# A change to a kernel

A Trainium2 kernel in raw Bass. Each change is traced through the code before it is run; then its result is given, and at the end why.

## The inputs

From the reference program:

~~~python
D_MODEL = 1024
BATCH = 1
SEQ = 512
DEPTH = 2
N_MIXERS = 2
HEAD_DIM = 128
N_MAIN_HEADS = 12
N_MEM_HEADS = 4
N_MEM = 256
INNER = (N_MAIN_HEADS + N_MEM_HEADS) * HEAD_DIM
MAIN_W = N_MAIN_HEADS * HEAD_DIM
MEM_W = N_MEM_HEADS * HEAD_DIM
RET_KEY_DIM = HEAD_DIM // 2
BLOCK_Q = 128
RET_CHUNK = 128
ROPE_BASE = 10000.0
EPS = 1e-6
NEG = -1e30
FOX_IN = 3 * MAIN_W + N_MAIN_HEADS + MEM_W + INNER
RET_IN = 2 * N_MAIN_HEADS * RET_KEY_DIM + MAIN_W + MEM_W + INNER
N_FOX = len(range(0, DEPTH, N_MIXERS))
N_RET = len(range(1, DEPTH, N_MIXERS))
DEPTH_2 = 1
CHUNK = 64
CONV_A_GROUPS = 8
CONV_A_GROUP_DIM = D_MODEL // 16
CONV_A_DIM = CONV_A_GROUPS * CONV_A_GROUP_DIM
CONV_A_WIDTH = 3
DN_HEADS = 4
DN_HEAD_DIM = D_MODEL // 8
DN_DIM = DN_HEADS * DN_HEAD_DIM
DN_CONV_WIDTH = 4
MIX_DIM = CONV_A_DIM + DN_DIM
IN_PROJ_DIM = 3 * CONV_A_DIM + 4 * DN_DIM + 2 * DN_HEADS
N_GROUPS = 4
EXPERTS_PER_GROUP = 8
N_EXPERTS = N_GROUPS * EXPERTS_PER_GROUP
TOP_K = 2
def setup_inputs(seed=0):
    out = dict(first_inputs(seed))
    for name, value in second_inputs(seed + 1).items():
        if name != "x":
            out[name + "_2"] = value
    return out
def setup_inputs(seed=0):
    import zlib
    import numpy as np
    out = dict(_drawn_inputs(seed))
    spreads = {}
    factors = {'mem_norm_g': 6.966}
    for name, (base, spread) in spreads.items():
        noise = np.random.default_rng([zlib.crc32(name.encode()), seed]).standard_normal(out[name].shape)
        drawn = base * np.exp(spread * noise) if base else spread * noise
        out[name] = __import__('jax').numpy.asarray(drawn.astype(out[name].dtype))
    for name, factor in factors.items():
        out[name] = (out[name] * factor).astype(out[name].dtype)
    return out
~~~

## The kernel

This version passes the check below. Parts that the changes do not touch are left out, as marked.

~~~python
import concourse.bass as bass
from concourse import mybir
from contextlib import ExitStack
F32 = mybir.dt.float32
F32R = mybir.dt.float32r
I32 = mybir.dt.int32
ALU = mybir.AluOpType
ACT = mybir.ActivationFunctionType
AX = mybir.AxisListType
P = 128
S = 512
D = 1024
NT = S // P
KD = D // P
# ... lines 15 to 28 left out
PANEL = 2048
RAW, SPLIT = 2, 3
NG, EPG = 4, 8
NE = NG * EPG
# ... lines 33 to 39 left out
NPAIR = NE // 2
# ... lines 41 to 125 left out
def panel_weights(pn, g):
# ... lines 127 to 153 left out
    return [[w[k * P:(k + 1) * P, c:c + width] for c in cols] for k in range(KD)]
# ... lines 155 to 157 left out
def program(nc, A, out):
# ... lines 159 to 211 left out
    with ExitStack() as ctx:
        top = [16512]
        def at(name, shape, dt=F32, offset=None):
            size = 4
            for n in shape[1:]:
                size *= n
            if offset is None:
                offset = top[0]
                top[0] += (size + 31) // 32 * 32
            t = nc.alloc_sbuf_tensor_at(name, shape, dt, offset=offset)
            return t, offset
        cst, _ = at("cst", [P, C_END])
        x, _ = at("x", [P, NT, D])
        gbc, o_gbc = at("gbc", [P, D])
        rope, _ = at("rope", [P, 2, S], offset=o_gbc)
        wn_raw, _ = at("wn_raw", [P, KD, N_END])
        wn_hi, _ = at("wn_hi", [P, KD, N_END], F32R)
        wn_lo, _ = at("wn_lo", [P, KD, N_END], F32R)
        st_, _ = at("stats", [P, 256])
        w_hi, o_w = at("w_hi", [P, SPLIT, PANEL], F32R)
        w_lo, _ = at("w_lo", [P, SPLIT, PANEL], F32R)
        w_raw, _ = at("w_raw", [P, RAW, PANEL])
        hT_hi, o_hT = at("hT_hi", [P, KD, S], F32R)
        hT_lo, _ = at("hT_lo", [P, KD, S], F32R)
        aux, o_aux = at("aux", [P, 2, 2, S])
        gbx, _ = at("gbx", [P, D], offset=o_aux)
        junk, _ = at("junk", [P, D], offset=o_hT + 24576)
        qT, o_q = at("qT", [P, 2, 2, S])
        kT, _ = at("kT", [P, 2, 2, S])
        v, _ = at("v", [P, 2, NT, 256])
        mT_hi, _ = at("mT_hi", [P, KD, NM], F32R, offset=o_q)
        mT_lo, _ = at("mT_lo", [P, KD, NM], F32R, offset=o_q + 4 * KD * NM)
        zs, o_z = at("zs", [P, 2, 2, S])
        kvS, _ = at("kvS", [P, 2 * NMEM * NM], offset=o_z)
        oT_hi, _ = at("oT_hi", [P, 2, 2, S], F32R)
        oT_lo, _ = at("oT_lo", [P, 2, 2, S], F32R)
        kmT, _ = at("kmT", [P, NMEM, NM])
        vm, _ = at("vm", [P, 2, MEM_W])
        sc1, _ = at("sc1", [P, 4 * NM], offset=top[0] - 8192)
        sc1_b, _ = at("sc1_b", [P, NM], offset=top[0] - 4096)
        sc, o_s = at("sc", [P, 2, S])
        pT, _ = at("pT", [P, 2, S])
        og, _ = at("og", [P, S])
        tz, _ = at("tz", [P, S])
        assert top[0] + 2048 <= nc.sbuf_usable_end
        negc, _ = at("negc", [NMAIN, S], offset=top[0])
        xn, _ = at("xn", [P, 2, D], offset=o_s)
        sq, o_sq = at("sq", [P, S], offset=o_s + 4096)
        rt, _ = at("rt", [P, S], offset=top[0])
        gbr = aux[:].rearrange("p a b s -> p (a b) s")
        gq, _ = at("gq", [P, 4, S], offset=o_q)
        gk, _ = at("gk", [P, 4, S], offset=o_q + 8192)
        gv, _ = at("gv", [P, 4, S], offset=o_q + 16384)
        gz, _ = at("gz", [P, 4, S], offset=o_q + 24576)
        ya_hi, _ = at("ya_hi", [P, 4, S], F32R, offset=o_q + 32768)
        ya_lo, _ = at("ya_lo", [P, 4, S], F32R, offset=o_q + 40960)
        o_f = o_q + 49152
        hb, _ = at("hb", [P, 2, S], offset=o_f)
        sg, _ = at("sg", [P, 2, 520], offset=o_f + 4096)
        tz2, _ = at("tz2", [P, S], offset=o_f + 8256)
        sq2, _ = at("sq2", [P, 4, S], offset=o_f + 10304)
        gT, _ = at("gT", [4, S], offset=o_f)
        vn, _ = at("vn", [P, 4, S], offset=o_f)
        kg, _ = at("kg", [P, 4, S], offset=o_f + 8192)
        kd = gv
        dt_, _ = at("dt", [P, S], offset=o_f + 16384)
        dT, _ = at("dT", [P, S], offset=o_f + 18432)
        dt2, _ = at("dt2", [P, S], offset=o_hT + 16384)
        dT2, _ = at("dT2", [P, S], offset=o_hT + 18432)
        dts, dTs = (dt_, dt2), (dT, dT2)
        bt, _ = at("bt", [P, 2, S], offset=o_gbc)
        bt2, _ = at("bt2", [P, 2, S], offset=o_f + 16384)
        def bt_(n):
            return (bt, bt2)[n % 4 // 2][:, n % 2, :]
        gs, _ = at("gs", [P, 512], offset=top[0])
        toks, _ = at("toks", [P, S], offset=top[0])
        nT, _ = at("nT", [36, S], offset=top[0])
        T_, _ = at("T", [P, 4, S], offset=o_hT)
        TT, _ = at("TT", [P, 4, S], offset=o_hT + 8192)
        U, _ = at("U", [P, 4, S], offset=o_hT + 16384)
        LT, _ = at("LT", [P, 4, S], offset=o_hT + 24576)
        nw, iT, ob = T_, LT, gk
        SS, _ = at("SS", [P, 2, S], offset=o_hT + 16384)
        vnw, _ = at("vnw", [P, 2, S], offset=o_hT + 16384 + 4096)
        yb_hi, _ = at("yb_hi", [P, 4, S], F32R, offset=o_hT)
        yb_lo, _ = at("yb_lo", [P, 4, S], F32R, offset=o_hT + 8192)
        vecs = st_[:, 140:140 + V_END]
        rowc = st_[:, 205:205 + R_END]
# ... lines 300 to 308 stand in the diff
        th, _ = at("th", [P, 2, 256], offset=o_hT)
        sg_, _ = at("msl", [P, 2, 256], offset=o_hT + 2048)
        mid, _ = at("mid", [P, 2, 256], offset=o_hT + 4096)
# ... lines 312 to 319 stand in the diff
            if s < 14:
                return m_a[:, s, :] if s < 6 else m_b[:, s - 6, :]
            return m_c[:, s - 14, :] if s < 16 else m_d[:]
        rb, _ = at("rb", [P, 2048], offset=o_hT)
        rT_hi, _ = at("rT_hi", [P, KD, S], F32R, offset=o_hT + 16384)
        rT_lo, _ = at("rT_lo", [P, KD, S], F32R, offset=o_w + 49152)
        xn_b, _ = at("xn_b", [P, 2, D], offset=o_f)
        junk_r, _ = at("junk_r", [P, D], offset=o_s + 8192)
        def xn_t(n, t):
            return xn[:, t % 2, :] if t < 2 or n != 6 else xn_b[:, t - 2, :]
# ... lines 330 to 333 left out
        oi = 16512 + 4 * C_END + 4 * NT * D + 4 * D
        ti, _ = at("ti", [P, NT], I32, offset=oi)
        di, _ = at("di", [P, 8], I32, offset=oi + 32)
        ix, _ = at("ix", [P, NB, 2], I32, offset=oi + 64)
        ixb = ix[:].bitcast(F32)
        ov, _ = at("ov", [P, NOV + 1], I32, offset=oi + 64 + 8 * NB)
        ix2, _ = at("ix2", [P, NPAIR], I32, offset=oi + 64 + 8 * NB + 4 * (NOV + 1))
        o_tg = oi + 64 + 8 * NB + 4 * (NOV + 1) + 4 * NPAIR
        tg, _ = at("tg", [P, 8, 2], I32, offset=o_tg)
        tgb = tg[:].bitcast(F32)
        ixf, _ = at("ixf", [P, NB], offset=o_tg + 64)
# ... lines 345 to 354 stand in the diff
            fld[name] = rb[:, c0:c0 + NT * n].rearrange("p (t n) -> p t n", t=NT)
            c0 += NT * n
        def col(n):
            nonlocal c0
# ... lines 359 to 387 left out
        PJ = [ctx.enter_context(nc.psum_tensor(f"PJ{i}", [P, D], F32)) for i in range(2)]
        PB = [ctx.enter_context(nc.psum_tensor(f"PB{i}", [P, S], F32)) for i in range(4)]
        PS, PT, PO = PB[0:2], PB[2], PB[3]
        def sem(name):
            return ctx.enter_context(nc.semaphore(name))
# ... lines 393 to 411 left out
        n_xn = sem("n_xn")
# ... lines 413 to 461 left out
        hn_st = [sem("hn_st0"), sem("hn_st1")]
        (r_mm, r_g, r_e, r_E, r_rk, r_dst, r_ov, r_tab, r_sc, r_ix, r_i2, r_set) = [
            sem(n) for n in ("r_mm", "r_g", "r_e", "r_E", "r_rk", "r_dst", "r_ov", "r_tab", "r_sc",
                             "r_ix", "r_i2", "r_set")]
        m_mm, x_tr, x_ca, x_cd = [sem(n) for n in ("m_mm", "x_tr", "x_ca", "x_cd")]
        x_g = [sem("x_g0"), sem("x_g1")]
        h_th, h_sl, h_mid, h_tr, h_cp, y_ev = [sem(n) for n in ("h_th", "h_sl", "h_mid", "h_tr", "h_cp", "y_ev")]
        r_oh, r_hg, r_hc = sem("r_oh"), sem("r_hg"), sem("r_hc")
# ... lines 470 to 503 left out
        def _(sp):
            sp.dma_start(xn[:], A["mem"].rearrange("(t p) d -> p t d", p=P)).then_inc(s_mem, 16)
            sp.dma_start(cst[:, C_ID:C_ID + P], A["cst"][:, C_ID:C_ID + P]).then_inc(s_id, 16)
            kv_back = [n for n, pn in enumerate(panels) if pn["layer"] == 1][0]
            for n, pn in enumerate(panels):
                if n == kv_back:
                    sp.wait_ge(v_done, 16)
                    sp.wait_ge(s_kv, 16)
                    sp.dma_start(kmT[:], A["scr_kv"][:, 0:NMEM * NM].rearrange("p (a b) -> p a b", a=NMEM)
                                 ).then_inc(s_kv, 16)
                    sp.dma_start(vm[:], A["scr_kv"][:, NMEM * NM:].rearrange("p (a b) -> p a b", a=2)
                                 ).then_inc(s_kv, 16)
                if n == 1:
                    sp.dma_start(x[:], A["x"].rearrange("(t p) d -> p t d", p=P)).then_inc(s_x, 16)
                if n == 2:
                    sp.dma_start(cst[:, C_ONE:], A["cst"][:, C_ONE:]).then_inc(s_cst, 16)
                    sp.dma_start(wn_raw[:], A["wn"].rearrange("(k p) n -> p k n", p=P)).then_inc(s_const, 16)
                    sp.dma_start(fb, A["rows"].broadcast_to([P, 20])).then_inc(s_const, 16)
                    sp.dma_start(vecs, A["vecs"]).then_inc(s_const, 16)
                    sp.dma_start(rowc, A["rowc"].broadcast_to([P, R_END])).then_inc(s_const, 16)
                if n >= RAW:
                    sp.wait_ge(hi_done, pieces[n - RAW])
                    sp.wait_ge(lo_done, pieces[n - RAW])
                sp.dma_start(w_raw[:, n % RAW, :], A["w_all"][n]).then_inc(raw_full[n % RAW], 16)
            def load_panel(e, j, n, full):
                one = slice(e, e + 1) if isinstance(e, int) else bass.ds(e, 1)
                sp.dma_start(m_slot(n), A["w_moe"][one, j].rearrange("o p n -> p (o n)")).then_inc(full, 16)
            sp.wait_ge(y_fin, 4)
            sp.wait_ge(mm_done, gdn_step)
            for n, (e, j) in enumerate(PANELS):
                if n == 5:
                    sp.wait_ge(mm_done, o2_first + 8)
                if n == 6:
                    sp.wait_ge(mm_done, NSTEP)
# ... lines 538 to 547 stand in the diff
            sp.wait_ge(r_ov, 1)
            with sp.register("sp_nov") as r:
                sp.reg_load(r, ov[0:1, NOV:NOV + 1])
                with sp.If(sp.snap(r) > 0):
                    sp.wait_ge(m_mm, len(PANELS))
                    for b in range(NOV):
                        with sp.register(f"sp_e{b}") as re:
                            sp.reg_load(re, ov[0:1, b:b + 1])
                            e = nc.s_assert_within(sp.snap(re), 0, NE - 1)
                            for j in range(6):
                                if b:
                                    sp.wait_ge(m_mm, len(PANELS) + 2 * b - (j < 4))
                                load_panel(e, j, j, m_full[j])
            for t in range(NT):
                sp.wait_ge(s_x1, 5 + t)
                sp.dma_start(out[0, t * P:(t + 1) * P, :], x[:, t, :]).then_inc(s_out, 16)
            sp.wait_ge(s_out, 64)
# ... lines 565 to 569 left out
        def _(pool):
            pool.dma_start(gbc[:], A["gains"][2:3, :].broadcast_to([P, D])).then_inc(s_gain, 16)
            for L in range(2):
                if L == 1:
                    pool.wait_ge(s_read, 56)
                pool.dma_start(gbx[:], A["gains"][L:L + 1, :].broadcast_to([P, D])).then_inc(s_gx, 16)
# ... lines 576 to 591 left out
            pool.dma_start(gbc[:], A["gains"][6:7, :].broadcast_to([P, D])).then_inc(s_gain, 16)
            pool.wait_ge(s_read, NUNIT)
            pool.dma_start(gbx[:], A["gains"][3:4, :].broadcast_to([P, D])).then_inc(s_gx, 16)
# ... lines 595 to 614 left out
            pool.dma_start(gbc[:], A["gains"][4:5, :].broadcast_to([P, D])).then_inc(s_gain, 16)
            pool.iota(ti[:], [[P, NT]], base=0, channel_multiplier=1).then_inc(r_set, 1)
            pool.memset(ix[:, :, 0], S).then_inc(r_set, 1)
            pool.memset(ix[:, :, 1], 0).then_inc(r_set, 1)
            pool.wait_ge(r_set, 3)
            pool.dma_start(A["scr_tab"].rearrange("(p b) o -> p b o", p=CAP), ix[0:CAP, :, :]).then_inc(r_tab, 16)
# ... lines 621 to 647 stand in the diff
                pool.reg_load(r, ov[0:1, NOV:NOV + 1])
                with pool.If(pool.snap(r) > 0):
                    pool.wait_ge(x_tr, NPAIR)
                    for b in range(NOV):
                        if b:
                            pool.wait_ge(x_tr, NPAIR + b)
                        gather(CAP, 0, ix[0:CAP, NE + b, 0:1], x_g[0])
        @block.scalar
        def _(act):
            ch = [0]
            def link(ins):
                ch[0] += 1
                ins.then_inc(a_ch, 1)
                act.wait_ge(a_ch, ch[0])
# ... lines 662 to 664 left out
            def split_hi(n, j):
                cnt = panels[n]["n"]
                w = PANEL // cnt
# ... lines 668 to 671 left out
                act.activation(w_hi[:, n % SPLIT, j * w:(j + 1) * w], w_raw[:, n % RAW, j * w:(j + 1) * w],
                               ACT.Copy).then_inc(hi_done, 1)
            def norm_squares(n):
# ... lines 675 to 683 left out
                for t in range(nt):
# ... lines 685 to 689 left out
                    act.activation(sd[:, t:t + 1], ss[:, t:t + 1], ACT.Sqrt, scale=1.0 / D,
                                   bias=epst).then_inc(n_sd, 1)
            def norm_hi(n):
                kind, nt = NORMS[n]
                dst = mT_hi if kind == "mem" else hT_hi
                for q in range(2 * nt):
                    t, hf = q // 2, q % 2
                    act.wait_ge(n_tr, 2 * tiles_before[n] + q + 1)
                    act.activation(dst[:, 4 * hf:4 * hf + 4, t * P:(t + 1) * P],
                                   PB[q % 4][:].rearrange("p (a b) -> p a b", a=4), ACT.Copy).then_inc(n_hi, 1)
            def narrow_out(n, w):
                act.wait_ge(nr_mm, n + 1)
                act.activation(nT[0:w, :], PB[1][0:w, :], ACT.Copy).then_inc(nr_sb, 1)
# ... lines 703 to 707 left out
            def forget_out():
                act.wait_ge(f_cum, 1)
                act.activation(negc[:], PB[1][0:NMAIN, :], ACT.Copy, scale=-1.0).then_inc(f_neg, 1)
            def slot(k, layer):
# ... lines 712 to 716 left out
                if in_layer(k - 1, layer) and units[k - 1]["kind"] != "ret":
# ... lines 718 to 721 left out
                    act.activation(pT[:, (k - 1) % 2, 0:un["w"]], PT[:, 0:un["w"]], ACT.Copy).then_inc(t_copied, 1)
# ... lines 723 to 734 left out
            def evacuate(s):
                st = steps[s]
                L, kind, c, pj = st["layer"], st["kind"], st["c"], PJ[s % 2]
# ... lines 738 to 740 left out
                if kind in ("cq", "ck", "cv"):
# ... lines 742 to 746 left out
                    act.activation(sg[:, m % 2, 3:3 + S], pj[:, 0:S], ACT.Copy).then_inc(freed_act, 1)
                    return
                if kind == "ah":
                    if st["half"]:
                        act.wait_ge(q_fin, 9 + c)
                    act.activation(hb[:, c, :], pj[:, 0:S], ACT.Copy).then_inc(freed_act, 1)
# ... lines 753 to 758 left out
                if kind == "kmT":
                    m = 2 * st["half"] + c
                    dst = kvS[:, m * NM:(m + 1) * NM] if st["src"] else kmT[:, m, :]
                    act.activation(dst, pj[:, 0:NM], ACT.Copy).then_inc(freed_act, 1)
                    return
                if kind == "vm":
# ... lines 765 to 767 left out
                    act.activation(dst, pj[:, 0:256], ACT.Copy).then_inc(freed_act, 1)
# ... lines 769 to 780 left out
                if kind == "q":
                    act.activation(qT[:, g % 2, c, :], pj[:, 0:S], ACT.Copy).then_inc(freed_act, 1)
                elif kind == "k":
                    act.activation(kT[:, g % 2, c, :], pj[:, 0:S], ACT.Copy).then_inc(freed_act, 1)
                elif kind == "v":
                    act.activation(v[:, g % 2, 2 * c:2 * c + 2, :].rearrange("p a b -> p (a b)"), pj[:, 0:S],
                                   ACT.Copy).then_inc(freed_act, 1)
                elif kind == "rqk":
                    act.activation((qT, kT)[c][:, g % 2, 1, :], pj[:, 0:S], ACT.Copy,
# ... lines 790 to 824 left out
            def decay_out():
# ... lines 826 to 828 left out
                act.activation(gT[:], PB[1][0:4, :], ACT.Copy).then_inc(d_gT, 1)
# ... lines 830 to 840 left out
            def delta_net():
                act.wait_ge(q_fin, 12)
                for c in range(4):
                    act.wait_ge(g_tr, c + 1)
                    act.activation(vn[:, c, :], PB[c][:], ACT.Copy, scale=0.5).then_inc(g_vn, 1)
# ... lines 846 to 850 left out
                for l in range(1, NLVL):
                    for c in range(4):
# ... lines 853 to 855 left out
                        act.activation(U[:, c, :], PB[c][:], ACT.Copy).then_inc(g_uc, 1)
                        n += 1
                for c in range(4):
                    act.wait_ge(g_nmm, c + 1)
                    act.activation(nw[:, c, :], PB[c][:], ACT.Copy).then_inc(g_nw, 1)
# ... lines 861 to 864 left out
                for c in range(4):
                    act.wait_ge(g_omm, c + 1)
                    act.activation(ob[:, :, c * P:(c + 1) * P], PB[1][:].rearrange("p (h n) -> p h n", h=4),
                                   ACT.Copy).then_inc(g_oe, 1)
# ... lines 869 to 877 left out
            def y_high(h):
                act.wait_ge(y_t, h + 1)
                act.activation(yb_hi[:, h, :], gz[:, h, :], ACT.Copy).then_inc(y_sd, 1)
# ... lines 881 to 894 left out
            def tile_squares(n, t):
# ... lines 896 to 904 left out
                act.activation(sd[:, t:t + 1], ss[:, t:t + 1], ACT.Sqrt, scale=1.0 / D, bias=epst).then_inc(n_sd, 1)
            def self_squares(t):
                act.wait_ge(freed_dve, dve_freed_layer[1] - (NT - 1 - t))
                link(act.activation(junk_r[:], x[:, t, :], ACT.Square, accum_out=rself[:, t:t + 1]))
                act.activation(rself[:, t:t + 1], rself[:, t:t + 1], ACT.Sqrt, scale=1.0 / D,
                               bias=epst).then_inc(z_sd, 1)
            def tile_hi(n, t):
                dst = rT_hi if n == 6 else hT_hi
                for hf in range(2):
                    act.wait_ge(n_tr, 2 * (tiles_before[n] + t) + hf + 1)
                    act.activation(dst[:, 4 * hf:4 * hf + 4, t * P:(t + 1) * P],
                                   tile_bank(n, t, hf)[:].rearrange("p (a b) -> p a b", a=4),
                                   ACT.Copy).then_inc(n_hi, 1)
# ... lines 918 to 924 left out
            for s, st in enumerate(steps):
# ... lines 926 to 968 left out
                if s == narrow_step - 3:
                    act.wait_ge(s_const, 64)
                    act.activation(wn_hi[:], wn_raw[:], ACT.Copy).then_inc(s_wn, 1)
# ... lines 972 to 980 left out
            def router_logits_out(t):
                ts = slice(t * P, (t + 1) * P)
                act.wait_ge(nr_mm, 3 + t)
                act.activation(nT[0:36, ts], (PB[1], PJ[0])[t % 2][0:36, ts], ACT.Copy).then_inc(nr_sb, 1)
            for t in range(NT):
                router_logits_out(t)
            act.wait_ge(r_g, 1)
# ... lines 988 to 995 stand in the diff
                return act.activation(mT[:, i, :], PB[2 + i][:, 0:256], ACT.Copy)
# ... lines 997 to 1003 stand in the diff
                    mT_copy((e - 1) % 2).then_inc(h_cp, 1)
                if e < NE:
                    act.wait_ge(m_mm, PANEL_NO[e, 3] + 1)
                    if e >= 2:
# ... lines 1008 to 1010 left out
                if p:
                    act.wait_ge(x_tr, p + 1)
                    x_copy_act(p % 2).then_inc(x_ca, 1)
# ... lines 1014 to 1018 left out
            with act.register("act_nov") as r:
                act.reg_load(r, ov[0:1, NOV:NOV + 1])
                with act.If(act.snap(r) > 0):
                    with act.Fori(0, NOV) as b:
                        act.wait_ge(x_tr, b + (NPAIR + 1))
                        x_copy_act(0).then_inc(x_ca, 1)
# ... lines 1025 to 1029 left out
                        act.wait_ge(c_mm, b * 4 + 4 * NPAIR)
                        y_copy(0).then_inc(y_ev, 1)
                    act.wait_ge(c_add, 8 * (NPAIR + NOV))
            link(act.activation(sd[:, 0:1], epst, ACT.Sqrt))
            for t in range(NT):
                act.wait_ge(c_add, 8 * (NPAIR - 1) + 2 * t + 2)
                link(act.activation(PJ[t % 2][:], x[:, t, :], ACT.Square, accum_out=ss[:, t:t + 1]))
                act.activation(sd[:, t:t + 1], ss[:, t:t + 1], ACT.Sqrt, scale=1.0 / D,
                               bias=epst).then_inc(n_sd, 1)
        @block.vector
        def _(dve):
            ch = [0]
            def link(ins):
                ch[0] += 1
                ins.then_inc(v_ch, 1)
                dve.wait_ge(v_ch, ch[0])
            def split_lo(n, j):
                cnt = panels[n]["n"]
                w = PANEL // cnt
# ... lines 1049 to 1052 left out
            def norm_scale(n):
# ... lines 1054 to 1073 left out
                for t in range(nt):
                    root(t)
                    if n == 6 and t >= 2:
                        dve.wait_ge(hn_st[t % 2], 16 * (t // 2))
# ... lines 1078 to 1143 left out
            def gate(k):
                un = units[k]
                L, g, h = un["layer"], un["g"], un["h"]
                par = g % 2
# ... lines 1148 to 1150 left out
                last = dve.scalar_tensor_tensor(og[:], PO[:], 0.5, zs[:, par, h, :], ALU.mult, ALU.mult)
# ... lines 1152 to 1155 left out
            def split_head(un):
                L, g, h = un["layer"], un["g"], un["h"]
                par = g % 2
# ... lines 1159 to 1182 left out
            def rotate(s):
# ... lines 1184 to 1190 left out
                dve.tensor_tensor(rt[:], PJ[s % 2][:, S:2 * S], rope[:, 1, :], ALU.mult).then_inc(freed_dve, 1)
                dve.wait_ge(freed_dve, st["freed"][1])
                buf = (qT, kT)[st["c"]][:, st["g"] % 2]
                link(dve.tensor_tensor(buf[:, 1, :], buf[:, 1, :], rope[:, 0, :], ALU.mult))
                dve.tensor_tensor(buf[:, 0, :], rt[:], buf[:, 1, :], ALU.add).then_inc(rot_done, 1)
# ... lines 1196 to 1378 left out
            def tile_scale(n, t):
# ... lines 1380 to 1394 left out
                dve.scalar_tensor_tensor(xn_t(n, t), x[:, t, :], rstd[:, t:t + 1], gain[:],
# ... lines 1396 to 1487 left out
            F = fld
# ... lines 1489 to 1495 left out
            link(dve.tensor_scalar(w32[:], rowc[:, R_I32:R_I32 + NE], -1.0, float(NE), ALU.mult, ALU.add))
# ... lines 1497 to 1503 left out
            link(dve.tensor_copy(F["L"], PB[0][:, 0:36 * NT].rearrange("p (t n) -> p t n", t=NT)))
            Lg = F["L"][:, :, 0:NG]
            first_max(Lg, NG, gmx, F["gw"], F["goh"], rowc[:, R_W4:R_W4 + NG])
            dve.tensor_tensor(F["gs"], Lg, wide(gmx, NG), ALU.subtract).then_inc(r_g, 1)
            link(dve.tensor_scalar(F["goh"], F["goh"], -1.0, -NEG, ALU.add, ALU.mult))
            Lm = F["Lm"]
            tt(Lm.rearrange("p t (g e) -> p t g e", g=NG),
               F["L"][:, :, NG:NG + NE].rearrange("p t (g e) -> p t g e", g=NG),
               F["goh"].unsqueeze(3).broadcast_to([P, NT, NG, EPG]), ALU.add)
            first_max(Lm, NE, m0, F["w32"], F["E0"], w32[:])
            link(dve.scalar_tensor_tensor(Lm, F["E0"], NEG, Lm, ALU.mult, ALU.add))
            first_max(Lm, NE, m1, F["w32"], F["E1"], w32[:])
            dve.tensor_tensor(F["E"], F["E0"], F["E1"], ALU.add).then_inc(r_E, 1)
            dve.wait_ge(r_e, 1)
            dve.tensor_tensor(de, m1, m0, ALU.subtract).then_inc(r_g, 1)
            red(gsum, F["ge"], ALU.add)
            link(dve.reciprocal(gp, gsum))
            dve.wait_ge(r_set, 1)
# ... lines 1522 to 1531 left out
            def all_tokens(row):
                return row.unsqueeze(1).unsqueeze(1).broadcast_to([P, 2, NT, NE])
            for i, o in enumerate((F["g01"], F["g1"])):
                tt(o, F[f"E{i}"][:, :, 0:2], wide(gates[:, NT * i:NT * i + NT], 2), ALU.mult)
            link(dve.tensor_tensor(F["g01"], F["g01"], F["g1"], ALU.add))
# ... lines 1537 to 1546 stand in the diff
            link(dve.tensor_scalar(ovc, cnt, -1.0 - HALF, 1.0 / CAP, ALU.add, ALU.mult))
            link(dve.tensor_scalar(ovc, ovc, ROUND, ROUND, ALU.add, ALU.max))
            link(dve.tensor_scalar(ovc, ovc, -ROUND, None, ALU.add))
            link(dve.tensor_tensor_scan(ovi, cst[:, C_ONE:C_ONE + NE], ovc, 0.0, ALU.mult, ALU.add))
            tt(ove, ovi, ovc, ALU.subtract)
            per_token(rk, rank.unsqueeze(1).broadcast_to([P, 2, NT, NE]))
# ... lines 1553 to 1555 left out
            link(dve.scalar_tensor_tensor(rk, qk_, -float(CAP), rk, ALU.mult, ALU.add))
            tt(blk, ovk, qk_, ALU.add)
            link(dve.scalar_tensor_tensor(blk, blk, float(NE - 1), ek, ALU.add, ALU.subtract))
            link(dve.tensor_scalar(tq, qk_, 1.0, None, ALU.min))
            tt(blk, blk, tq, ALU.mult)
# ... lines 1561 to 1572 stand in the diff
            link(dve.tensor_reduce(cx[:, 0:NOV], c7, AX.X, ALU.add))
            link(dve.tensor_scalar(cx[:, 0:NOV], cx[:, 0:NOV], float(NE - 1), None, ALU.min))
            link(dve.tensor_copy(cx[:, NOV:NOV + 1], ovi[:, NE - 1:NE]))
            dve.tensor_copy(ov[:], cx).then_inc(r_ov, 1)
            def hidden_silu(i):
                return dve.scalar_tensor_tensor(sg_[:, i, :], th[:, i, :], 1.0, PJ[0][:, S * i:S * i + 256],
                                                ALU.add, ALU.mult)
            def hidden_mid(i, b):
                gate_ = hg01[:, b:b + 1] if b < 2 else hg[:, b:b + 1]
                return dve.scalar_tensor_tensor(mid[:, i, :], sg_[:, i, :], gate_,
                                                PJ[0][:, S * i + 256:S * i + S], ALU.mult, ALU.mult)
            def slot_rows(i, b):
                dve.tensor_scalar(G[:, i, :], toks[:], ixf[:, b:b + 1], None, ALU.is_equal).then_inc(h_G, 1)
            def y_low(i):
                dve.tensor_tensor(yl[:, i, :], PJ[1][:, S * i:S * i + S], yh[:, i, :].bitcast(F32),
                                  ALU.subtract).then_inc(y_lo, 1)
            def add_tile(n, t, banks):
# ... lines 1590 to 1592 left out
                for c in range(2):
                    xc = x[:, t, c * S:(c + 1) * S]
                    dve.tensor_tensor(xc, xc, banks[c][:], ALU.add).then_inc(c_add, 1)
            def last_banks(t):
                return PB[0:2] if t % 2 == 0 else PB[2:4]
            def table_out():
                dve.wait_ge(r_ix, 32)
                for par in range(2):
                    rows = slice(par * CAP, par * CAP + CAP)
                    dve.tensor_copy(ix2[rows, :], ix[rows, par:NE:2, 0]).then_inc(r_i2, 1)
# ... lines 1603 to 1608 left out
            for e in range(NE + 1):
# ... lines 1610 to 1629 left out
                if p:
                    dve.wait_ge(x_tr, p + 1)
                    x_copy_dve(p % 2).then_inc(x_cd, 1)
# ... lines 1633 to 1636 left out
            for t in range(NT):
                add_tile(NPAIR - 1, t, last_banks(t))
            with dve.register("dve_nov") as r:
                dve.reg_load(r, ov[0:1, NOV:NOV + 1])
                with dve.If(dve.snap(r) > 0):
                    for b in range(NOV):
                        dve.wait_ge(x_tr, NPAIR + 1 + b)
                        x_copy_dve(0).then_inc(x_cd, 1)
                        dve.wait_ge(c_mm, 4 * (NPAIR + b))
# ... lines 1646 to 1652 left out
                        for t in range(NT):
                            add_tile(NPAIR + b, t, PB[0:2])
# ... lines 1655 to 1662 left out
        def _(pe):
# ... lines 1664 to 1675 left out
            def narrow(n, c0, w):
                for k in range(KD):
                    last = mm3(pe, PB[1][0:w, :], (wn_hi[:, k, c0:c0 + w], wn_lo[:, k, c0:c0 + w]),
                               (hT_hi[:, k, :], hT_lo[:, k, :]), k == 0, k == KD - 1)
                last.then_inc(nr_mm, 1)
            def narrow_tile(t):
# ... lines 1682 to 1685 left out
                for k in range(KD):
                    last = mm3(pe, PB[1][0:8, ts], (wn_hi[:, k, N_BA:N_BA + 8], wn_lo[:, k, N_BA:N_BA + 8]),
                               (hT_hi[:, k, ts], hT_lo[:, k, ts]), k == 0, k == KD - 1)
# ... lines 1689 to 1704 left out
            def products(s, middle):
                st = steps[s]
                kind, c, n = st["kind"], st["c"], st["panel"]
                pj = PJ[s % 2]
# ... lines 1709 to 1713 left out
                if kind in ("kmT", "q", "k", "rqk", "z", "cq", "ck", "cv", "gz", "ah", "ac", "ab"):
                    wh, wl = w_view(n, KD)
                    rh, rl = (mT_hi, mT_lo) if kind == "kmT" else (hT_hi, hT_lo)
                    wd = NM if kind == "kmT" else S
                    for k in range(KD):
                        if k == KD // 2:
# ... lines 1720 to 1751 left out
                elif kind == "o":
                    wh, wl = w_view(n, 2)
                    par = st["g"] % 2
# ... lines 1755 to 1763 left out
            def scores(k):
                un = units[k]
                par, h, i, w, b = un["g"] % 2, un["h"], un["i"], un["w"], k % 2
# ... lines 1767 to 1804 left out
            def values(k):
                un = units[k]
                par, h, i, w = un["g"] % 2, un["h"], un["i"], un["w"]
# ... lines 1808 to 1941 left out
            def tile_transpose(n, t):
                pe.wait_ge(n_xn, tiles_before[n] + t + 1)
                if n == 5:
                    for hf in range(2):
                        if t or hf:
                            pe.wait_ge(n_lo, 2 * tiles_before[5] + max(2 * t + hf - 2, 0))
                        for a in range(4):
                            k = 4 * hf + a
                            last = pe.transpose(tile_bank(n, t, hf)[:, a * P:(a + 1) * P],
                                                xn_t(n, t)[:, k * P:(k + 1) * P], ident)
# ... lines 1952 to 1956 left out
                for hf in range(2):
                    if t >= back:
                        pe.wait_ge(n_lo, 2 * (tiles_before[n] + t - back) + hf + 1)
                    for a in range(4):
                        k = 4 * hf + a
                        last = pe.transpose(tile_bank(n, t, hf)[:, a * P:(a + 1) * P],
                                            xn_t(n, t)[:, k * P:(k + 1) * P], ident)
                    last.then_inc(n_tr, 1)
            def router_logits(t):
                ts = slice(t * P, (t + 1) * P)
                pe.wait_ge(n_lo, 2 * (tiles_before[6] + t + 1))
                for k in range(KD):
                    last = mm3(pe, (PB[1], PJ[0])[t % 2][0:36, ts], (wn_hi[:, k, N_R:N_R + 36], wn_lo[:, k, N_R:N_R + 36]),
                               (rT_hi[:, k, ts], rT_lo[:, k, ts]), k == 0, k == KD - 1)
# ... lines 1971 to 1975 left out
            for s, st in enumerate(steps):
# ... lines 1977 to 2012 left out
                if s >= 1 and steps[s - 1]["kind"] == "rqk":
                    pe.wait_ge(rr_ready, rope_no(s - 1) + 1)
                    pe.matmul(PJ[(s - 1) % 2][:, S:2 * S], cst[:, C_PERM:C_PERM + P],
# ... lines 2016 to 2040 left out
            E4 = fld["E"]
# ... lines 2042 to 2051 left out
            def pair_transpose(buf):
                for k in range(KD):
                    last = pe.transpose(PB[k // 4][:, (k % 4) * P:(k % 4 + 1) * P], xs[:, buf, k * P:(k + 1) * P],
                                        ident)
                return last
            def gate_up_panel(j, n, i, buf, half):
                w = m_slot(n)
                for kk in range(2):
                    k = 2 * j + kk
                    for c in range(2):
                        last = pe.matmul(PJ[0][c * CAP:(c + 1) * CAP, S * i:S * i + S],
                                         xT[:, buf, k, half * CAP:(half + 1) * CAP],
                                         w[:, kk * D + c * S:kk * D + (c + 1) * S], start=(k == 0), stop=(k == KD - 1))
# ... lines 2065 to 2069 left out
            def down_panel(j, n, i):
                w = m_slot(n)
                for kk in range(2):
                    for c in range(2):
                        last = pe.matmul(PJ[1][c * CAP:(c + 1) * CAP, S * i:S * i + S],
                                         mT[:, i, kk * P + j * CAP:kk * P + (j + 1) * CAP],
                                         w[:, kk * D + c * S:kk * D + (c + 1) * S],
                                         start=(j == 0 and kk == 0), stop=(j == 1 and kk == 1))
                return last
            def combine(n, t, banks, experts):
                parts = [(i, y) for i in experts for y in (yh, yl)]
                for m, (i, y) in enumerate(parts):
                    for c in range(2):
                        rows = slice(c * CAP, (c + 1) * CAP)
                        last = pe.matmul(banks[c][:], G[rows, i, t * P:(t + 1) * P], y[rows, i, :],
                                         start=(m == 0), stop=(m == len(parts) - 1))
                last.then_inc(c_mm, 1)
            def pair_combine(p, t):
# ... lines 2088 to 2090 left out
                if p == NPAIR - 1:
# ... lines 2092 to 2094 left out
                if t == 0:
                    pe.wait_ge(x_ca, min(p + 3, NPAIR))
                    pe.wait_ge(x_cd, min(p + 3, NPAIR))
                else:
                    pe.wait_ge(c_add, 8 * p + 2 * t)
                combine(p, t, PB[0:2], (0, 1))
# ... lines 2101 to 2110 stand in the diff
                pair_transpose(p % 2).then_inc(x_tr, 1)
            F01 = fld["g01"]
# ... lines 2113 to 2129 stand in the diff
                        pe.wait_ge(x_ca, e // 2 + 1)
                        pe.wait_ge(x_cd, e // 2 + 1)
                    if e >= 2:
                        pe.wait_ge(h_mid, e - 1)
                for j in range(4):
# ... lines 2135 to 2141 left out
                        panel_ready(n)
                        gate_up_panel(j, n, e % 2, e // 2 % 2, e % 2).then_inc(m_mm, 1)
                    if e % 2 and e >= 3:
                        pair_combine((e - 3) // 2, j)
                if next_pair(e):
# ... lines 2147 to 2152 stand in the diff
                    for j in range(2):
                        n = PANEL_NO[e - 1, 4 + j]
                        panel_ready(n)
                        down_panel(j, n, (e - 1) % 2).then_inc(m_mm, 1)
            for t in range(NT):
                pair_combine(NPAIR - 1, t)
            with pe.register("pe_nov") as r:
                pe.reg_load(r, ov[0:1, NOV:NOV + 1])
                with pe.If(pe.snap(r) > 0):
                    with pe.Fori(0, NOV) as b:
                        pe.wait_ge(x_g[0], b * 16 + 8 * NPAIR)
                        pe.wait_ge(c_add, b * 8 + 8 * NPAIR)
                        pair_transpose(0).then_inc(x_tr, 1)
                        pe.wait_ge(x_ca, b + (NPAIR + 1))
                        pe.wait_ge(x_cd, b + (NPAIR + 1))
# ... lines 2168 to 2183 left out
                        for t in range(NT):
                            pe.wait_ge(c_add, b * 8 + (8 * NPAIR + 2 * t))
                            combine(NPAIR, t, PB[0:2], (0,))
# ... lines 2187 to 2207 left out
def kernel(**inputs):
# ... lines 2209 to 2216 left out
    dn = g["w_down_2"][0].reshape(NE, 2, 2, P, D)
    cst, rope, decay = constants(np)
    arrays = {
        "x": g["x"][0], "mem": g["mem"][0],
        "w_all": np.stack([packed_panel(np, pn, g) for pn in make_schedule()[0]]),
        "w_moe": np.concatenate([gu.transpose(0, 1, 3, 2, 5, 4, 6).reshape(NE, 4, P, PANEL),
                                 dn.transpose(0, 1, 3, 2, 4).reshape(NE, 2, P, PANEL)], axis=1),
# ... lines 2224 to 2238 left out
    out = nc.dram_tensor("out_0", (1, S, D), F32, kind="ExternalOutput").ap()
    A["scr_tab"] = nc.dram_tensor("scr_tab", (CAP * NB, 2), I32).ap()
    A["scr_h"] = nc.dram_tensor("scr_h", (S, D), F32).ap()
# ... lines 2242 to 2247 left out
~~~

## The check

Each version is built for the chip and then run in the instruction-level simulator with its race detector on. The run must end, and the outputs must be finite and agree with the reference within bounds. A version can fail by a data race, a semaphore race, a deadlock, NaN or inf, wrong values, a read of memory that it has not written, or a refusal by the build. The simulator fills memory that was never written with NaN and refuses most reads of bytes that still belong to an earlier tile.

## Change 1, to the kernel above

~~~diff
--- before.py
+++ after.py
@@ -300,9 +300,9 @@
         m_a, _ = at("m_a", [P, 6, PANEL], offset=o_aux)
         m_b, _ = at("m_b", [P, 8, PANEL], offset=o_w)
         m_c, _ = at("m_c", [P, 2, PANEL], offset=o_hT + 16384)
-        m_d, _ = at("m_d", [P, PANEL], offset=o_f)
         o_m = o_aux + 4 * 6 * PANEL
-        xs, _ = at("xs", [P, 2, D], offset=o_m)
+        m_d, _ = at("m_d", [P, PANEL], offset=o_m)
+        xs, _ = at("xs", [P, 2, D], offset=o_f)
         yh, _ = at("yh", [P, 2, S], F32R, offset=o_s)
         yl, _ = at("yl", [P, 2, S], F32R, offset=o_s + 4096)
         G, _ = at("G", [P, 2, S], F32R, offset=o_s + 8192)
@@ -312,8 +312,6 @@
         mT, _ = at("mT", [P, 2, 256], offset=o_hT + 6144)
         xT, _ = at("xT", [P, 2, KD, P], offset=o_hT + 8192)
         def next_pair(e):
-            if e == 1:
-                return 1
             return e // 2 + 1 if e >= 2 and e % 2 == 0 and e // 2 + 1 < NPAIR else 0
         def m_slot(n):
             s = n % NSLOT
@@ -345,10 +343,10 @@
         hg, _ = at("hg", [P, NB], offset=o_tg + 64 + 4 * NB)
         w32, _ = at("w32", [P, NE], offset=o_tg + 64 + 8 * NB)
         assert o_tg + 64 + 8 * NB + 4 * NE <= oi + 4 * KD * N_END
-        OH, _ = at("OH", [P, NT, P], offset=o_hT + 8192 + 4 * KD * P)
+        OH, _ = at("OH", [P, NT, 2 * P], offset=o_hT + 8192 + 4 * KD * P)
         fld, c0 = {}, 0
         for name, n in (("L", 36), ("gs", 4), ("ge", 4), ("gw", 4), ("goh", 4), ("Lm", 32),
-                        ("w32", 32), ("E0", 32), ("E1", 32), ("E", 32), ("tm", 32), ("tm1", 32), ("r01", 2),
+                        ("w32", 32), ("E0", 32), ("E1", 32), ("E", 32), ("tm", 32), ("tm1", 32), ("r01", 4),
                         ("g01", 2), ("g1", 2)):
             if name == "E0":
                 o_E = c0
@@ -538,10 +536,6 @@
                 if n == 12:
                     sp.wait_ge(r_mm, 1)
                     sp.dma_start(toks[:], A["toks"].broadcast_to([P, S])).then_inc(s_tok, 16)
-                if n == 16:
-                    sp.wait_ge(x_tr, 1)
-                    for par in range(2):
-                        sp.wait_ge(hn_st[par], 16 * NT // 2)
                 if n >= NSLOT:
                     sp.wait_ge(m_mm, n - NSLOT + 1)
                 load_panel(e, j, n, m_full[n % NSLOT])
@@ -621,27 +615,28 @@
             for t in range(NT):
                 pool.wait_ge(n_xn, tiles_before[6] + t + 1)
                 pool.dma_start(A["scr_h"][t * P:(t + 1) * P, :], xn_t(6, t)).then_inc(hn_st[t % 2], 16)
-            pool.memset(xs[:], 0.0).then_inc(r_set, 1)
-            pool.wait_ge(r_set, 4)
             pool.dma_start(gbc[:], A["gains"][5:6, :].broadcast_to([P, D])).then_inc(s_gain, 16)
             pool.wait_ge(r_tab, 16)
             pool.wait_ge(r_dst, 1)
             for n in range(8):
                 pool.indirect_dma_start(A["scr_tab"], bass.IndirectOffsetOnAxis(ap=di[:, n:n + 1], axis=0),
                                         tg[:, n, :], None).then_inc(r_sc, 16)
+            pool.wait_ge(x_tr, 2)
+            pool.wait_ge(hn_st[0], 16 * NT // 2)
+            pool.wait_ge(hn_st[1], 16 * NT // 2)
+            pool.memset(xs[:], 0.0).then_inc(r_set, 1)
+            pool.wait_ge(r_set, 4)
             pool.wait_ge(r_sc, 128)
             for par in range(2):
                 pool.dma_start(ix[par * CAP:par * CAP + CAP, :, :],
                                A["scr_tab"].rearrange("(p b) o -> p b o", p=CAP)).then_inc(r_ix, 16)
             pool.wait_ge(r_i2, 2)
-            pool.wait_ge(hn_st[0], 16 * NT // 2)
-            pool.wait_ge(hn_st[1], 16 * NT // 2)
             def gather(rows, buf, at, done):
                 pool.indirect_dma_start(xs[0:rows, buf, :], None, A["scr_h"],
                                         bass.IndirectOffsetOnAxis(ap=at, axis=0),
                                         bounds_check=S - 1, oob_is_err=False).then_inc(done, 16)
-            for p in range(1, NPAIR):
-                if p >= 3:
+            for p in range(2, NPAIR):
+                if p >= 4:
                     pool.wait_ge(x_tr, p - 1)
                 gather(P, p % 2, ix2[:, p:p + 1], x_g[p % 2])
             with pool.register("pool_nov") as r:
@@ -988,8 +983,8 @@
             act.activation(fld["ge"], fld["gs"], ACT.Exp).then_inc(r_e, 1)
             act.wait_ge(r_g, 2)
             act.activation(de, de, ACT.Exp).then_inc(r_e, 1)
-            def x_copy_act(buf, bank=PB[0]):
-                return act.activation(xT[:, buf, 0:4, :].rearrange("p a b -> p (a b)"), bank[:], ACT.Copy)
+            def x_copy_act(buf, bank=PB[0][:]):
+                return act.activation(xT[:, buf, 0:4, :].rearrange("p a b -> p (a b)"), bank, ACT.Copy)
             def tanh_half(i):
                 return act.activation(th[:, i, :], PJ[0][:, S * i:S * i + 256], ACT.Tanh, scale=0.5)
             def mT_copy(i):
@@ -997,7 +992,9 @@
             def y_copy(i):
                 return act.activation(yh[:, i, :], PJ[1][:, S * i:S * i + S], ACT.Copy)
             act.wait_ge(x_tr, 1)
-            x_copy_act(0, PB[2]).then_inc(x_ca, 1)
+            x_copy_act(0, PB[2][:]).then_inc(x_ca, 1)
+            act.wait_ge(x_tr, 2)
+            x_copy_act(1, PJ[1][:, 0:S]).then_inc(x_ca, 1)
             for e in range(NE + 1):
                 if e:
                     act.wait_ge(h_tr, e)
@@ -1537,10 +1534,9 @@
             per_token(ek, all_tokens(rowc[:, R_I32:R_I32 + NE]))
             dve.wait_ge(r_rk, 1)
             rank = PB[1][:, 0:NT * NE].rearrange("p (t n) -> p t n", t=NT)
-            link(dve.tensor_copy(F["r01"], rank[:, :, 0:2]))
+            link(dve.tensor_copy(F["r01"], rank[:, :, 0:4]))
             dve.wait_ge(s_tok, 16)
-            for t in range(NT):
-                for i in range(2):
+            for t, i in [(t, i) for pr in (0, 2) for t in range(NT) for i in (pr, pr + 1)]:
                     dve.tensor_scalar(OH[:, t, i * CAP:(i + 1) * CAP], toks[:, 0:CAP], F["r01"][:, t, i:i + 1],
                                       F["E"][:, t, i:i + 1], ALU.is_equal, ALU.mult).then_inc(r_oh, 1)
             link(dve.tensor_copy(cnt, PB[1][:, NT * NE:(NT + 1) * NE]))
@@ -1561,12 +1557,14 @@
             tt(blk, blk, ek, ALU.add)
             link(dve.scalar_tensor_tensor(tq, rk, float(NB), blk, ALU.mult, ALU.add))
             dve.tensor_copy(di[:], tq).then_inc(r_dst, 1)
-            def x_copy_dve(buf, bank=PB[1]):
-                return dve.tensor_copy(xT[:, buf, 4:8, :].rearrange("p a b -> p (a b)"), bank[:])
+            def x_copy_dve(buf, bank=PB[1][:]):
+                return dve.tensor_copy(xT[:, buf, 4:8, :].rearrange("p a b -> p (a b)"), bank)
             dve.wait_ge(x_tr, 1)
-            x_copy_dve(0, PB[3]).then_inc(x_cd, 1)
+            x_copy_dve(0, PB[3][:]).then_inc(x_cd, 1)
             dve.wait_ge(r_hg, 1)
             dve.tensor_scalar(hg01, PB[0][:, 0:2], 0.5, None, ALU.mult).then_inc(r_hc, 1)
+            dve.wait_ge(x_tr, 2)
+            x_copy_dve(1, PJ[1][:, S:2 * S]).then_inc(x_cd, 1)
             c7 = cmp7.rearrange("p (j e) -> p j e", j=NOV)
             tt(c7, ovi.unsqueeze(1).broadcast_to([P, NOV, NE]),
                rowc[:, R_J:R_J + NOV].unsqueeze(2).broadcast_to([P, NOV, NE]), ALU.is_le)
@@ -2101,10 +2099,10 @@
             def panel_ready(n):
                 pe.wait_ge(m_full[n % NSLOT], 16 * (n // NSLOT + 1))
             def transpose_next(p):
-                pe.wait_ge(x_g[p % 2], 16 * ((p + 1) // 2))
+                pe.wait_ge(x_g[p % 2], 16 * (p // 2))
                 pe.wait_ge(x_ca, p)
                 pe.wait_ge(x_cd, p)
-                if p == 1:
+                if p == 2:
                     pe.wait_ge(r_hc, 1)
                 if p >= 3:
                     pe.wait_ge(c_add, 8 * (p - 2))
@@ -2113,17 +2111,22 @@
             for t in range(NT):
                 pe.wait_ge(n_xn, tiles_before[6] + t + 1)
             pe.wait_ge(r_oh, 2 * NT)
-            for k in range(KD):
-                for t in range(NT):
-                    last = pe.matmul(PB[2 + k // 4][:, (k % 4) * P:(k % 4 + 1) * P],
-                                     xn_t(6, t)[:, k * P:(k + 1) * P], OH[:, t, :], start=(t == 0), stop=(t == NT - 1))
-            last.then_inc(x_tr, 1)
+            def pair_rows(p, banks):
+                for k in range(KD):
+                    for t in range(NT):
+                        last = pe.matmul(banks[k // 4][:, (k % 4) * P:(k % 4 + 1) * P],
+                                         xn_t(6, t)[:, k * P:(k + 1) * P], OH[:, t, p * P:(p + 1) * P],
+                                         start=(t == 0), stop=(t == NT - 1))
+                last.then_inc(x_tr, 1)
+            pair_rows(0, (PB[2][:], PB[3][:]))
             for i in range(2):
                 for t in range(NT):
                     for c in range(2):
                         last = pe.matmul(PB[0][c * CAP:(c + 1) * CAP, i:i + 1], OH[:, t, i * CAP:(i + 1) * CAP],
                                          F01[:, t, i:i + 1], start=(t == 0), stop=(t == NT - 1))
             last.then_inc(r_hg, 1)
+            pe.wait_ge(r_oh, 4 * NT)
+            pair_rows(1, (PJ[1][:, 0:S], PJ[1][:, S:2 * S]))
             for e in range(NE + 1):
                 if e < NE:
                     if e % 2 == 0:
@@ -2147,6 +2150,9 @@
                     transpose_next(next_pair(e))
                 if e:
                     pe.wait_ge(h_cp, e)
+                    if e == 1:
+                        pe.wait_ge(x_ca, 2)
+                        pe.wait_ge(x_cd, 2)
                     if e >= 3:
                         pe.wait_ge(y_ev, e - 2)
                         pe.wait_ge(y_lo, e - 2)
~~~

### Trace

1. The diff, in order.
 - `m_d` moves from `o_f` to `o_m`, and `xs` from `o_m` to `o_f`.
 - `next_pair(1)` now gives 0.
 - `OH` widens to `[P, NT, 2 * P]`; field `r01` goes from 2 to 4.
 - SP drops the `n == 16` waits on `x_tr` and `hn_st`.
 - Pool runs the `xs` memset later, behind `x_tr` 2 and `hn_st`; gathers start at p=2 and are gated from p=4.
 - ACT and DVE take AP banks and gain a copy of pair 1 from `PJ[1]`.
 - DVE copies 4 rank columns and makes 16 one-hot blocks.
 - PE's `x_g` threshold becomes `16 * (p // 2)`, and the `r_hc` wait moves to p == 2.
 - PE gains `pair_rows(1)` into `PJ[1]`, behind `r_oh` 4*NT.
 - PE at e == 1 waits for `x_ca` and `x_cd` 2.

2. Addresses. `aux` has 8192 bytes, so o_q = o_aux+8192 and o_f = o_q+49152 = o_aux+57344. `o_m` = o_aux+49152 = o_f-8192. `m_d` takes 8192 bytes, o_m to o_f. `xs` takes o_f to o_f+8192. `kmT` (4096) and `vm` (4096) put `o_s` at o_f+8192, so `xs` ends where `yh` begins. `o_m` is assigned before the new `m_d` line. No partial overlap arises among these.

3. Does the load of panel 16 into `m_d` meet a live reader now that its waits are gone? The bytes are o_q+40960 to o_q+49152, which were `oT_lo` and then `ya_lo`. Both feed PE steps. SP has already executed `if n == 6: sp.wait_ge(mm_done, NSTEP)`, so those steps are finished. The removed waits protected `xn_b` at o_f, where `m_d` no longer lies. The removal matches the move.

4. `xs` now lies on `xn_b`, which holds tiles 2 and 3. Its late readers are the `scr_h` stores and PE's `pair_rows(0)` and `pair_rows(1)`. Pool waits `x_tr` 2 and both `hn_st` at 16*4//2 = 32, two stores each, before `pool.memset(xs[:], 0.0)`. `x_tr` reaches 2 on the last matmul of `pair_rows(1)`, and the Trainium skill's TensorE page says matmuls complete in program order, so every earlier PE read is covered. `r_set` 4 is awaited before any gather. This alias is safe.

5. `OH` occupies 4*256*4 = 4096 bytes at o_hT+12288, ending at o_hT+16384, exactly where `m_c` starts. `xT` buffer 1 has the same 4096 bytes. Can a copy into `xT[:, 1]` overwrite a one-hot still in use? ACT and DVE each wait `x_tr` 2 before `x_copy_act(1, ...)` and `x_copy_dve(1, ...)`. The gate matmuls that read `OH` precede `pair_rows(1)` on PE. Copies into buffer 0 end at o_hT+12288. No reader is left.

6. One-hot order. The list runs pr=0: (t0,i0),(t0,i1)...(t3,i1), eight increments; then pr=2: i=2,3 for t0..t3, eight more. PE waits 2*NT = 8 for columns 0:128 and 4*NT = 16 for columns 128:256. DVE is strict FIFO, so count 8 means all of the first half. While PE reads `OH[:, t, 0:P]`, DVE writes disjoint columns. `r01` has 4 entries and the copy supplies 4. `ix[rows, par:NE:2, 0]` makes pair 1 experts 2 and 3, which agrees with i=2,3.

7. Fields. The widths sum to 276 before `r01`, so it starts at float 1104 and `g01` at 1120; named fields end at 1136 rather than 1128. Later columns move by 8 floats inside the 2048 of `rb`. Their list is left out, so the total cannot be formed. `g01` lies under `mid`, but PE reads it before `x_tr` 2, and DVE awaits that count before any `hidden_mid`.

8. `PJ[1]` as the target. The router logits use `PB[1]` and `PJ[0]`, and older steps and tile banks are evacuated before the logits by the `n_lo` waits. Each chunk k completes t=0..3 before the next starts, so a start that clears bank bits breaks no open group. ACT reads bank `0:S` and DVE reads `S:2*S`, different banks. Does the first down product collide? At e=1 PE waits `x_ca` 2 and `x_cd` 2 before `down_panel`. Gate-up products for e=0,1 write only `PJ[0]`. The collision closes there.

9. Copy counts: initial copies give `x_ca` = `x_cd` = 2. `next_pair(2)` = 2, so `transpose_next(2)` waits for 2, gives `x_tr` 3, and both copies wait `x_tr` 3 and reach 3. e=4 needs e//2+1 = 3, available. e=28 handles p=15, giving `x_tr` 16 and copies 16; e=30 gives none. `pair_combine(0, 0)` at e=3 waits min(3,16) = 3, met. p=3 waits `c_add` 8, from pair 0 combined at e=3.

10. Gather counts: p=2 is the first on `x_g[0]`, 16*(2//2) = 16. p=3 is first on `x_g[1]`, 16. p=4 is 32; p=14 and p=15 are 112, seven gathers each. The overflow branch waits `x_g[0]` 128 + 16b: seven regular gathers plus its own first make 128. A pool gather for p=4 waits `x_tr` 3, which is pair 2's transpose out of buffer 0; p=15 waits 14, pair 13's transpose. No slot is overwritten early.

11. PSUM at the first pair transpose. PE writes `PB[0]` and `PB[1]` at e=2. `r_hc` 1 covers the `hg01` read of `PB[0]`; `x_cd` 2 comes after `cnt` and rank were read from `PB[1]`. Transposes for `mT` go through `PB[2+i]`; `x_ca`/`x_cd` 1 before e=0 covers the old copies from `PB[2]` and `PB[3]`.

12. Could the new waits close a cycle? Pool at `x_tr` 2 needs PE, PE needs `r_oh` 16, and DVE reaches 16 before it needs `r_ix` or `x_tr`. Pool has already issued the scatters. DVE's wait for `x_tr` 2 follows its `x_tr` 1 copy, and PE needs no later DVE work to reach 2. The first gather that PE needs is now the one for p=2, later than before. No cycle is visible. The exact place of `table_out()` in the loop is left out.

13. Operand legality: the bank arguments are now APs, sliced again by columns; each product is at most 128 fp32 columns in one bank. ACT and DVE may read PSUM. All pool work stays in SBUF or DRAM. Empty slots become zeros from `OH`.

14. Weighing: the riskiest access is `xs` over `xn_b`, closed by `pool.wait_ge(x_tr, 2)` with the two `hn_st` waits; next is `PJ[1]`, closed by the e == 1 waits. Only the unseen column list leaves doubt. The forecast is a pass.

Verdict before the run: it passes the check (chance of passing: 88 in 100).

### Result

The version failed with a data race.

~~~text
RaceCondition: Single-core race (core 0)
WRITE(yh_121) without proper synchronization with prior op READ(xn_83) that updates hn_st0 to 16, but this WRITE only waited on hn_st0 >= 0. The prior op is SDMA packets on SWDGE queue 0 (qPoolDynamic) engines 0,1,2,3,4,5,6,7,8,9,10,11,12,13,14,15 (#23 on engine 0).
Prior Instruction I-1641 :  PL DMACopy wait:S[n_xn]>=15 out=[dt.float32@scr_h_set:[[1024, 128], [1, 1024]]] in=[dt.float32@xn_83_set:[[2048, 128], [1, 1024]]] queue=qPoolDynamic mode=Copy oob_is_err=True cce_op=AluOpType.bypass single_packet=False ant_dge_precooked=False  update:S[hn_st0]+=16
Current Instruction I-3552 : ACT Activation wait:S[m_mm]>=10 out=[dt.float32r@yh_121_set:[[1024, 128], [1, 512]]] in=[dt.float32@PJ1_set:[[1024, 128], [1, 512]], 0, 1, 0] func=ActivationFunctionType.Copy  update:S[y_ev]++1
~~~

## Trying a fix

ACT's `y_copy(0)` writes `yh` while Pool's store of `xn` tile 0 to `scr_h` may still be reading. Both start at `o_s`. The write waits only for `m_mm` 10: four gate-up panels each of e=0 and e=1, then two down panels of e=0. Before the change, `transpose_next(1)` stood ahead of those down panels and waited on `x_g[1]`; its gather followed Pool's two `hn_st` waits. Making `next_pair(1)` return 0 removed that link. `x_tr` 2 covers PE's reads, not the DMA's. `yl`, at `o_s + 4096`, lies on tile 1, stored under `hn_st[1]`, and has lost the same link. PE must await 32 on both before the first down panel. One place there orders both writers, and 32 also avoids a partial count shared by two stores.

~~~diff
--- before.py
+++ after.py
@@ -2152,4 +2152,6 @@
                     pe.wait_ge(h_cp, e)
                     if e == 1:
+                        pe.wait_ge(hn_st[0], 16 * NT // 2)
+                        pe.wait_ge(hn_st[1], 16 * NT // 2)
                         pe.wait_ge(x_ca, 2)
                         pe.wait_ge(x_cd, 2)
~~~

All four stores finish before PE issues the down products behind `m_mm` 10, so `yh` is ordered; `yl` reads `yh` and those products, so it likely follows the same chain. Each semaphore reaches exactly 32 from stores that Pool issues before its own `x_tr` 2 wait, so no cycle forms. No space changes. The remaining risk is another access, in lines left out, that leaned on the removed pair 1 gather. Chance of passing: 86 in 100.

The patched version passed the check.

The run confirms that the check passes with both `hn_st` waits on PE; the patched version was not run on a chip. The patch cures the fault and keeps pair 1's products from `xn`. It gives up overlap of unfinished stores with the first down products, which the earlier chain excluded too. Waits on ACT before `y_copy(0)` and on DVE before `y_low(0)` would be narrower. That `yl` is covered rests partly on left-out waits.

## Why change 1 failed

The deciding rule is from the Trainium skill's DMA page: the ordering available after a DMA is its completion semaphore, and only the full increment says that its engines are done. A wait on PE's matmul count or on the copies' counts says nothing about a store unless some engine in that chain knows it complete, for example because it has awaited the store's count. Before the change Pool had, ahead of the gather of pair 1, and PE inherited it through `x_g[1]`. A chip could thus store `yh` data in `scr_h`; that was not run.

The trace in hindsight. Step 2 is true of the names it checks but stopped short: it named `yh` only as the end of `xs` and did not ask about `xn`, which shares `o_s` to `o_s`+8192 with `yh` and `yl`. Step 4 then weighed the `scr_h` stores only against `xs` over `xn_b`, and settled the two `hn_st` waits for Pool alone.

Step 8 took `x_ca` and `x_cd` at 2 as enough before `down_panel`, asking about `PJ[1]` but not about the next writer, `yh`. No step asked which order left with `if e == 1: return 1` and the gather of p=1, though the lines were printed. After the change the first such chain to PE starts at `transpose_next(2)`, at e=2, after `m_mm` has reached 10. Step 14 was therefore false where it said that only the unseen column list left doubt. The patched version puts the missing waits beside the ones that step 8 relied on.

The counts in steps 9 and 10 hold on recount. The removed SP waits at n == 16 were not what protected `yh`, since `m_mm` 10 needs only ten panels' products.

To carry over. When a change removes or moves a wait, or work that carried one to other engines, such as a gather or a transpose, list every access that was ordered behind earlier work only through that chain. Recheck each against the bytes that the earlier work reads or writes, including aliases whose offsets the change leaves alone.
